# A change to a kernel

A Trainium2 kernel in Tile. Each change is traced through the code before it is run; then its result is given, and at the end why.

## The inputs

From the reference program:

~~~python
D_MODEL = 1024
BATCH = 1
SEQ = 256
DEPTH = 1
HEAD_DIM = 64
N_HEADS_A = 8
WIDTH_A = N_HEADS_A * HEAD_DIM
KV_RANK = 128
N_IDX_HEADS = 4
IDX_DIM = 64
INDEX_TOPK = 256
N_HEADS_B = 8
WIDTH_B = N_HEADS_B * HEAD_DIM
Q_BLOCK = 128
N_BUCKETS = 32
MAX_DISTANCE = 128
N_EXPERTS = 32
TOP_K = 4
D_EXPERT = 1024
SWIGLU_LIMIT = 7.0
SWIGLU_ALPHA = 1.702
MOE_BLOCK = 256
LN_EPS = 1e-5
RMS_EPS = 1e-6
DN_ALPHA = (2 * DEPTH) ** 0.25
DN_BETA = (8 * DEPTH) ** -0.25
COL_SPLITS = (WIDTH_A, KV_RANK, N_IDX_HEADS * IDX_DIM, IDX_DIM, N_IDX_HEADS,
              WIDTH_B, WIDTH_B, WIDTH_B, D_MODEL, D_MODEL)
N_COLS = sum(COL_SPLITS)
kernel_name = "hybrid_dsa_stickbreak_moe_deepnorm"
_drawn_inputs = setup_inputs
def setup_inputs(seed: int = 0) -> dict:
    key = jax.random.key(seed)
    ks = jax.random.split(key, 24)
    L, D, E, F = DEPTH, D_MODEL, N_EXPERTS, D_EXPERT
    def nrm(k, shape, s):
        return jax.random.normal(k, shape, jnp.float32) * s
    col_scale = jnp.concatenate([
        jnp.ones((sum(COL_SPLITS[:7]),), jnp.float32),
        jnp.full((WIDTH_B,), DN_BETA, jnp.float32),
        jnp.ones((2 * D,), jnp.float32)])
    return {
        "x": nrm(ks[0], (BATCH, SEQ, D), 1.0),
        "c": nrm(ks[1], (BATCH, D), 1.0),
        "rel_bias": nrm(ks[2], (N_BUCKETS, N_HEADS_A), 0.5),
        "w_ada": nrm(ks[3], (L, D, 6 * D), 0.5 * D ** -0.5),
        "b_ada": nrm(ks[4], (L, 6 * D), 0.01),
        "w_in": nrm(ks[5], (L, D, N_COLS), D ** -0.5) * col_scale,
        "g_kv": 1.0 + nrm(ks[6], (L, KV_RANK), 0.02),
        "w_uk": nrm(ks[7], (L, KV_RANK, N_HEADS_A, HEAD_DIM), KV_RANK ** -0.5),
        "w_uv": nrm(ks[8], (L, KV_RANK, N_HEADS_A, HEAD_DIM), KV_RANK ** -0.5 * DN_BETA),
        "w_a_out": nrm(ks[9], (L, WIDTH_A, D), WIDTH_A ** -0.5 * DN_BETA),
        "w_b_out": nrm(ks[10], (L, WIDTH_B, D), WIDTH_B ** -0.5 * DN_BETA),
        "w_o": nrm(ks[11], (L, D, D), D ** -0.5 * DN_BETA),
        "ln1_g": 1.0 + nrm(ks[12], (L, D), 0.02),
        "ln1_b": nrm(ks[13], (L, D), 0.01),
        "w_router": nrm(ks[14], (L, D, E), D ** -0.5),
        "b_router": nrm(ks[15], (L, E), 0.01),
        "w_gu": nrm(ks[16], (L, E, D, 2 * F), D ** -0.5),
        "b_gu": nrm(ks[17], (L, E, 2 * F), 0.01),
        "w_dn": nrm(ks[18], (L, E, F, D), F ** -0.5 * DN_BETA),
        "b_dn": nrm(ks[19], (L, E, D), 0.01),
        "ln2_g": 1.0 + nrm(ks[20], (L, D), 0.02),
        "ln2_b": nrm(ks[21], (L, D), 0.01),
    }
def setup_inputs(seed=0):
    import zlib
    import numpy as np
    out = dict(_drawn_inputs(seed))
    spreads = {}
    factors = {'rel_bias': 8.0,
     'b_ada': 8.0,
     'g_kv': 8.0,
     'w_uk': 6.267,
     'w_uv': 4.103,
     'w_a_out': 4.181,
     'ln1_g': 22.683,
     'ln1_b': 42.523,
     'b_router': 200.0,
     'b_gu': 200.0,
     'b_dn': 200.0,
     'ln2_g': 26.686,
     'ln2_b': 48.755,
     'w_b_out': 8.0,
     'w_router': 3.055,
     'w_gu': 4.088,
     'w_dn': 3.631}
    for name, (base, spread) in spreads.items():
        noise = np.random.default_rng([zlib.crc32(name.encode()), seed]).standard_normal(out[name].shape)
        drawn = base * np.exp(spread * noise) if base else spread * noise
        out[name] = __import__('jax').numpy.asarray(drawn.astype(out[name].dtype))
    for name, factor in factors.items():
        out[name] = (out[name] * factor).astype(out[name].dtype)
    return out
~~~

## The kernel

This version passes the check below. Parts that the changes do not touch are left out, as marked.

~~~python
import math
from contextlib import ExitStack
import numpy as np
import concourse.bass as bass
import concourse.tile as tile
from concourse import mybir
from concourse._compat import with_exitstack
F32 = mybir.dt.float32
F32R = mybir.dt.float32r
BF16 = mybir.dt.bfloat16
I32 = mybir.dt.int32
AF = mybir.ActivationFunctionType
ALU = mybir.AluOpType
AX = mybir.AxisListType
S = 256
D = 1024
# ... lines 17 to 21 left out
E = 32
F = 1024
CAP = 128
NB = 32
ALPHA = 2.0 ** 0.25
LN_EPS = 1e-5
RMS_EPS = 1e-6
NEG = -1.0e30
GONE = -3.0e38
LIMIT = 7.0
SW = 1.702
SILU_MAX = float(np.float32(SW * LIMIT / (1.0 + math.exp(-SW * LIMIT))))
def bucket_onehot():
    n = np.maximum(np.arange(384) - 127, 0)
    nf = np.maximum(n, 1).astype(np.float32)
# ... lines 37 to 43 stand in the diff
    def tile(self, shape, dt, name, tag=None):
        self.n += 1
        return self.pool.tile(shape, dt, name=name, tag=self.ids[(self.n - 1) % len(self.ids)])
@with_exitstack
def trunk_kernel(ctx: ExitStack, tc: tile.TileContext, i, out):
    nc = tc.nc
# ... lines 50 to 54 left out
    const = ctx.enter_context(tc.tile_pool(name="const", bufs=1))
    keep = ctx.enter_context(tc.tile_pool(name="keep", bufs=1))
    wring = ctx.enter_context(tc.tile_pool(name="wring", bufs=3))
    hl = ctx.enter_context(tc.tile_pool(name="hl", bufs=4))
    dram = ctx.enter_context(tc.tile_pool(name="dram", bufs=1, space=bass.MemoryType.DRAM))
    ident = const.tile([128, 128], F32, name="ident")
    flip = const.tile([128, 128], F32, name="flip")
    before = const.tile([128, 128], F32, name="before")
    ones = const.tile([128, 128], F32, name="ones")
    iota = const.tile([128, 256], F32, name="iota")
    tok = const.tile([128, 2], F32, name="tok")
    sel = const.tile([128, 32], F32R, name="sel")
    nc.vector.memset(ones, 1.0)
    nc.gpsimd.affine_select(ident, ones, [[-1, 128]], ALU.is_equal, 0.0, base=0, channel_multiplier=1)
    nc.gpsimd.affine_select(flip, ones, [[1, 128]], ALU.is_equal, 0.0, base=-127, channel_multiplier=1)
    nc.gpsimd.affine_select(before, ones, [[1, 128]], ALU.is_gt, 0.0, base=0, channel_multiplier=-1)
    nc.gpsimd.iota(iota, [[1, 256]], base=1, channel_multiplier=0, allow_small_or_imprecise_dtypes=True)
    nc.gpsimd.iota(tok, [[128, 2]], base=1, channel_multiplier=1, allow_small_or_imprecise_dtypes=True)
    sel4 = [const.tile([128, 32], F32, name=f"sel4{q}") for q in range(4)]
    for q in range(4):
        nc.gpsimd.affine_select(sel4[q], ones[:, :32], [[-1, 32]], ALU.is_equal, 0.0, base=-32 * q,
                                channel_multiplier=1)
    nc.gpsimd.tensor_tensor(sel4[0], sel4[0], sel4[1], ALU.add)
    nc.gpsimd.tensor_tensor(sel4[2], sel4[2], sel4[3], ALU.add)
    nc.gpsimd.tensor_tensor(sel, sel4[0], sel4[2], ALU.add)
# ... lines 80 to 85 left out
    def row_load(dst, src, n):
        nc.sync.dma_start(dst, bass.AP(tensor=src.tensor, offset=src.offset, ap=[[0, 128], [1, n]]))
    def bcast_load(pool, src, n, name, tag=None):
        t = pool.tile([128, n], F32, name=name, tag=tag or name)
        row_load(t, src, n)
        return t
    stat_ins = []
    def layer_stats(sp, src, tag):
        st = sp.tile([128, 2, 6], F32, name="st_" + tag, tag="st", bufs=4)
        for a in range(2):
            stat_ins.append(nc.vector.bn_stats(st[:, a, :], src[:, a * 512:(a + 1) * 512]))
# ... lines 97 to 103 stand in the diff
        sq = nc.scalar.activation(rs, mv[:, 1:2], AF.Sqrt, bias=eps_ln)
# ... lines 105 to 116 stand in the diff
        feed["loads"].append((key, src, shape, n, pieces))
    def pump(ahead=NRING):
        while feed["issued"] < len(feed["loads"]) and feed["issued"] - feed["retired"] < ahead:
            key, src, shape, n, pieces = feed["loads"][feed["issued"]]
            w = wring.tile(shape, F32, name="w", tag="w")
            step = shape[1] // pieces
            for k in range(0, shape[1], step):
                nc.sync.dma_start(w[:, k:k + step, :n] if n else w[:, k:k + step], src[:, k:k + step])
# ... lines 125 to 135 left out
    for name, (c0, c1) in cols.items():
        queue_load(name, w_in[:, :, c0:c1], [128, 8, 512], c1 - c0, pieces=2 if name == "kv" else 1)
# ... lines 138 to 142 left out
    for nh in range(2):
        queue_load(("w_o", nh), i["w_o"][0].rearrange("(k p) n -> p k n", p=128)[:, :, nh * 512:(nh + 1) * 512],
# ... lines 145 to 157 left out
    end = {}
    for e, part in order:
        for a in range(2):
            if part < 2:
                c0 = a * F + part * 512
# ... lines 163 to 166 left out
        end[e, part] = len(units) - 1
    parts = {}
    def conv(n):
# ... lines 170 to 173 left out
        if w.shape[1] == 8:
            src = w[:, 2 * q:2 * q + 2, :]
            if key == "kv":
                src = src[:, :, :452]
        else:
            src = w[:, q:q + 1, :]
# ... lines 180 to 191 left out
    sp = ctx.enter_context(tc.tile_pool(name="sp", bufs=1))
    wk = ctx.enter_context(tc.tile_pool(name="wk", bufs=2))
    banks = ctx.enter_context(tc.tile_pool(name="banks", bufs=1, space=PSUM))
    big = Rot(sp, ("g0", "g1", "g2"))
    pj, mm, tp = Rot(banks, ("b0", "b1", "b2")), Rot(banks, ("b3", "b4", "b5")), Rot(banks, ("b6", "b7"))
# ... lines 197 to 201 left out
    for tt in range(2):
        nc.sync.dma_start(x[:, tt, :], i["x"][0, tt * 128:(tt + 1) * 128, :])
    pump()
    psc = tp.tile([128, 8], F32, name="psc", tag="tp")
    nc.tensor.transpose(psc, c8, ident[:8, :8])
    csig = sp.tile([128, 8], F32, name="csig")
    nc.scalar.activation(csig, psc, AF.Sigmoid)
    cs = sp.tile([128, 8], F32, name="cs")
    nc.vector.tensor_mul(cs, csig, psc)
    def pin(ins, j=0):
        if j < 4:
            tc.keep_in_program_order(ins)
    def ada_acc(j, step):
        w = feed["tiles"]["ada", j]
        a = wk.tile([128, 512], F32, name="ada", tag="ada")
        pin(nc.vector.tensor_scalar(a, w[:, 0, :], cs[:, 0:1], None, op0=ALU.mult), j)
        for k in range(1, 8):
            pin(nc.vector.scalar_tensor_tensor(a, w[:, k, :], cs[:, k:k + 1], a, op0=ALU.mult, op1=ALU.add), j)
# ... lines 220 to 223 left out
    psb = tp.tile([128, 4, 12], F32, name="psb", tag="tp")
    for q in range(4):
        nc.tensor.transpose(psb[:, q, :], b12[:, q * 128:(q + 1) * 128], ident[:12, :12])
    bcol = sp.tile([128, 4, 12], F32, name="bcol")
    nc.scalar.copy(bcol[:, :, 0:2], psb[:, :, 0:2])
    nc.scalar.activation(bcol[:, :, 2:4], psb[:, :, 2:4], AF.Copy, bias=1.0)
    def ada_cols(j, mid=()):
        w = feed["tiles"]["ada", j]
        a = wk.tile([128, 512], F32, name="ada", tag="ada")
        pscol[j] = banks.tile([128, 4], F32, name="psa", tag=f"b{j}" if j < 3 else "b6")
        for kh in range(2):
            for g in mid if kh else ():
                low_part(g)
            for k in range(4 * kh, 4 * kh + 4):
                if k == 0:
                    pin(nc.vector.tensor_scalar(a, w[:, 0, :], cs[:, 0:1], None, op0=ALU.mult))
                elif k not in PK:
                    pin(nc.vector.scalar_tensor_tensor(a, w[:, k, :], cs[:, k:k + 1], a, op0=ALU.mult, op1=ALU.add))
            for q in range(4):
                for k in PK:
                    if k // 4 == kh:
                        tc.keep_in_program_order(
                            nc.tensor.matmul(pscol[j][:, q:q + 1], w[:, k, q * 128:(q + 1) * 128], cs[:, k:k + 1],
                                             start=(k == PK[0] and q == 0), stop=False))
        for q in range(4):
            tc.keep_in_program_order(
# ... lines 250 to 256 stand in the diff
        tc.keep_in_program_order(nc.scalar.copy(d, pscol[j][:, q]))
        nc.gpsimd.tensor_add(d, d, bcol[:, q, j])
    pscol = {}
    def ada_rows(j, row, plus, step):
        a = yield from ada_acc(j, step)
        yield
        ps = tp.tile([128, 512], F32, name="psr", tag="tp")
        nc.tensor.matmul(ps, ones, a, start=True, stop=False)
        nc.tensor.matmul(ps, sel[:64, j:j + 1].to_broadcast([64, 128]), b2, start=False, stop=True)
        r = a[0:1, :]
        nc.scalar.activation(r, ps[0:1, :], AF.Copy, bias=plus)
        q = j % 2
        nc.gpsimd.dma_start(modrow[row:row + 1, q * 512:(q + 1) * 512], r)
    sh1 = sp.tile([128, 8], F32, name="sh1")
    sc1 = sp.tile([128, 8], F32, name="sc1")
    hH = sp.tile([128, 8, S], F32R, name="hH")
    hL = sp.tile([128, 8, S], F32R, name="hL")
    xns = sp.tile([128, 2, D], F32, name="xns", tag="gaT")
# ... lines 275 to 294 stand in the diff
    hfs = {}
    def run(g):
        for _ in g:
            pass
    xst = []
    ada_cols(0)
    for tt in range(2):
        xst.append(layer_stats(wk, x[:, tt, :], f"x{tt}"))
    ada_cols(2)
    for tt in range(2):
        mv, rs = xst[tt]
        pin(nc.vector.reciprocal(rs, rs))
        pin(nc.vector.tensor_scalar(xns[:, tt, :], x[:, tt, :], mv[:, 0:1], rs, op0=ALU.subtract, op1=ALU.mult))
# ... lines 308 to 320 left out
    wuk = sp.tile([128, 512], F32, name="wuk", tag="qiT")
# ... lines 322 to 338 left out
    wukT = sp.tile([128, 4, 128], F32, name="wukT")
    pt = tp.tile([128, 4, 128], F32, name="pt", tag="tp")
# ... lines 341 to 363 left out
    def mult_N(n, evac):
# ... lines 365 to 370 left out
        for q in range(2):
            k = 2 * kp + q
            for tt in range(2):
                ts = slice(tt * 128, (tt + 1) * 128)
# ... lines 375 to 389 left out
    qiT = sp.tile([128, 2, S], F32, name="qiT")
# ... lines 391 to 394 left out
    late = {}
# ... lines 396 to 398 left out
    def evac_gate(which, q):
        def f(a, ps):
            if which not in late:
                late[which] = sp.tile([128, 8, S], F32, name=which + "T", tag="gaT" if which == "ga" else "biasT")
# ... lines 403 to 411 left out
        pp = [mm.tile([128, 2, S], F32, name=f"psh{a}", tag="mm") for a in range(2)]
# ... lines 413 to 418 left out
    def rows_T(src, nb):
        pt = tp.tile([128, 4, 128], F32, name="pt", tag="tp")
# ... lines 421 to 426 left out
    def sparse_prepare():
        pts = []
        for tt in range(2):
            pt = tp.tile([128, 4, 128], F32, name="pt", tag="tp")
# ... lines 431 to 433 left out
            ts = slice(tt * 128, (tt + 1) * 128)
# ... lines 435 to 442 left out
        for tt in range(2):
            nk = 128 * (tt + 1)
            dg = slice(nk - 128, nk)
            ts = slice(tt * 128, (tt + 1) * 128)
            sco = sp.tile([128, nk + 8], F32, name=f"sco{tt}")
            nc.gpsimd.memset(sco[:, nk:], NEG)
            pp = [mm.tile([128, 2, S], F32, name=f"psi{a}", tag="mm") for a in range(2)]
# ... lines 450 to 453 left out
            for a in range(2):
                rl = wk.tile([128, 2, S], F32, name="rl", tag="rl")
# ... lines 456 to 466 left out
        for tt in range(2):
# ... lines 468 to 472 left out
        for dst, swap in ((ckT.rearrange("p (a d) -> p a d", a=2), False), (ckR, True)):
            pt = tp.tile([128, 2, 128], F32, name="pt", tag="tp")
# ... lines 475 to 478 left out
        for r in range(TOPK // 8):
            for tt in range(2):
                m8 = wk.tile([128, 8], F32, name="m8", tag="m8", bufs=4)
# ... lines 482 to 485 left out
        for tt in range(2):
# ... lines 487 to 493 left out
    def absorb():
        for q in range(2):
            head_pairs(q, lambda hs, hp: wukT[hs, hp, :], lambda hs, hp: qaT[hs, hp, :], S,
                       lambda hh, ps: nc.scalar.activation(qlT[:, 4 * q:4 * q + 4][:, hh], ps, AF.Copy,
                                                           scale=64.0 ** -0.5))
            yield
    def sparse(q, tt):
        nk = 128 * (tt + 1)
        ts = slice(tt * 128, (tt + 1) * 128)
        lm = big.tile([128, 4, nk], F32, name="lm")
        mx = wk.tile([128, 4], F32, name="mx", tag="mx")
        sums = wk.tile([128, 4], F32, name="sums", tag="sums")
        back = madd[tt][:, ::-1]
        nc.gpsimd.tensor_add(lm, biasT[:, 4 * q:4 * q + 4, :nk], back[:, None, :].to_broadcast([128, 4, nk]))
        for hp in range(2):
            ps = mm.tile([128, 2, S], F32, name="psl", tag="mm")
            for a in range(2):
                h = 4 * q + 2 * hp + a
                nc.tensor.matmul(ps[:, a, :nk], qlT[:, h, ts], ckT[:, S - nk:], start=True, stop=True)
            for a in range(2):
                g = 2 * hp + a
                nc.vector.tensor_tensor_reduce(lm[:, g, :], ps[:, a, :nk], lm[:, g, :], 1.0, GONE,
                                               ALU.add, ALU.max, mx[:, g:g + 1])
        nc.vector.tensor_scalar_mul(mx, mx, -1.0)
        for g in range(4):
            nc.scalar.activation(lm[:, g, :], lm[:, g, :], AF.Exp, bias=mx[:, g:g + 1],
                                 accum_out=sums[:, g:g + 1])
        nc.vector.reciprocal(sums, sums)
        for g in range(4):
            nc.vector.tensor_scalar_mul(lm[:, g, :], lm[:, g, :], sums[:, g:g + 1])
        yield
        yield
        pTs = [rows_T(lm[:, g, :], tt + 1) for g in range(2)]
        yield
        ps = mm.tile([128, 4, 128], F32, name="pso", tag="mm")
        for g in range(4):
            for sb in range(tt + 1):
                nc.tensor.matmul(ps[:, g, :], ckR[:, sb + 1 - tt, :], pTs[g][:, sb, :], start=(sb == 0), stop=(sb == tt))
            if g < 2:
                pTs.append(rows_T(lm[:, 2 + g, :], tt + 1))
            if g == 1:
                yield
        nc.scalar.copy(qlT[:, 4 * q:4 * q + 4, ts], ps)
    def sparse_out():
        late["oaH"] = sp.tile([128, 4, S], F32R, name="oaH", tag="qaT")
        late["oaL"] = sp.tile([128, 4, S], F32R, name="oaL", tag="kv")
        for hq in range(2):
            ps = mm.tile([128, 2, S], F32, name="psoa", tag="mm")
            for b in range(2):
                for a in range(2):
                    h = 4 * hq + 2 * b + a
                    nc.tensor.matmul(ps[a * 64:(a + 1) * 64, b, :], wuv[:, h * 64:(h + 1) * 64], qlT[:, h, :],
                                     start=True, stop=True)
            hs = slice(2 * hq, 2 * hq + 2)
            nc.scalar.copy(late["oaH"][:, hs, :], ps)
            nc.vector.tensor_sub(late["oaL"][:, hs, :], ps, late["oaH"][:, hs, :].bitcast(F32))
            yield
    starts = []
    for tt in range(2):
        nk = 128 * (tt + 1)
        st = sp.tile([128, 4, nk + 1], BF16, name=f"start{tt}")
# ... lines 555 to 557 left out
    def stick(q, tt):
        nk = 128 * (tt + 1)
        pw = nk + 1
        ts = slice(tt * 128, (tt + 1) * 128)
        dg = slice(nk - 128, nk)
        fl = big.tile([128, 4, pw], F32, name="fl")
        be = big.tile([128, 4, nk], F32, name="be")
        nc.gpsimd.memset(fl[:, :, nk:], 0.0)
        def put(hh, ps):
            nc.scalar.activation(fl[:, hh, :nk], ps, AF.Sigmoid, scale=-0.125)
            nc.scalar.activation(be[:, hh, :], ps, AF.Sigmoid, scale=0.125)
        head_pairs(q, lambda hs, hp: qbT[hs, hp, ts], lambda hs, hp: kbT[hs, hp, :nk], nk, put)
        nc.gpsimd.affine_select(fl[:, :, dg], fl[:, :, dg], [[0, 4], [-1, 128]], ALU.is_gt, 1.0,
                                base=0, channel_multiplier=1)
        nc.gpsimd.affine_select(be[:, :, dg], be[:, :, dg], [[0, 4], [-1, 128]], ALU.is_gt, 0.0,
                                base=0, channel_multiplier=1)
        flf = fl.rearrange("p h k -> p (h k)")
        n = 4 * pw
        yield
        nc.vector.tensor_tensor_scan(flf[:, 1:][:, ::-1], flf[:, 1:][:, ::-1], starts[tt][:, :n - 1][:, ::-1],
                                     0.0, op0=ALU.mult, op1=ALU.add)
        nc.vector.tensor_mul(be, be, fl[:, :, 1:])
        yield
        pTs = [rows_T(be[:, g, :], tt + 1) for g in range(2)]
        yield
        ps = mm.tile([128, 2, 128], F32, name="psob", tag="mm")
        for g in range(4):
            h = 4 * q + g
            a = g % 2
            for sb in range(tt + 1):
                nc.tensor.matmul(ps[a * 64:(a + 1) * 64, g // 2, :], vb[:, sb, h * 64:(h + 1) * 64],
                                 pTs[g][:, sb, :], start=(sb == 0), stop=(sb == tt))
            if g < 2:
                pTs.append(rows_T(be[:, 2 + g, :], tt + 1))
            if g == 1:
                yield
        hs = slice(2 * q, 2 * q + 2)
        nc.scalar.copy(obH[:, hs, ts], ps)
        nc.vector.tensor_sub(obL[:, hs, ts], ps, obH[:, hs, ts].bitcast(F32))
    def chain(*gs):
        for g in gs:
            yield from g
            yield
    def rows_of(js, step):
# ... lines 602 to 611 stand in the diff
        for g in list(live):
            try:
                next(g)
            except StopIteration:
                live.remove(g)
# ... lines 617 to 626 left out
    gate1 = bcast_load(sp, modrow[0:1, :], D, "gate1", "qbT")
    l1g = bcast_load(sp, i["ln1_g"], D, "l1g", "kbT")
    l1b = big.tile([128, D], F32, name="l1b")
    row_load(l1b, i["ln1_b"], D)
# ... lines 631 to 636 left out
    sc2 = big.tile([128, D], F32, name="sc2")
    row_load(sc2, modrow[2:3, :], D)
    sh2 = big.tile([128, D], F32, name="sh2")
    row_load(sh2, modrow[1:2, :], D)
# ... lines 641 to 646 left out
    pt = tp.tile([128, 2, 8], F32, name="ptm")
# ... lines 648 to 651 left out
    wm = [sp.tile([128, 8, E], F32, name=f"wm{r}", tag=("ckv", "kiT")[r]) for r in range(2)]
    wsum = sp.tile([128, 2, E], F32, name="wsum", tag="ma0")
    for r in range(2):
        nc.gpsimd.tensor_mul(wm[r], wr, mc[:, r, :, None].to_broadcast([128, 8, E]))
        nc.vector.tensor_reduce(wsum[:, r, :], wm[r].rearrange("p k e -> p e k"), AX.X, ALU.add)
    ps = tp.tile([128, 2, E], F32, name="pss2")
    nc.tensor.matmul(ps, ones, wsum, start=True, stop=False)
    nc.tensor.matmul(ps[:, 0, :], ones[0:1, :], br, start=False, stop=True)
    s2 = sp.tile([128, 2, E], F32, name="s2", tag="sco0")
    nc.scalar.copy(s2[:, 0, :], ps[:, 0, :])
    nc.scalar.mul(s2[:, 1, :], ps[:, 1, :], -1.0)
    gaT, gbT = late["ga"], late["gb"]
    mH = sp.tile([128, 8, S], F32R, name="mH", tag="hH")
    mL = sp.tile([128, 8, S], F32R, name="mL", tag="hL")
    for oH, oL, g, ids in ((late["oaH"], late["oaL"], gaT, (0, 1, 2, 3)), (obH, obL, gbT, (4, 5, 6, 7))):
        pp = [banks.tile([128, 2, S], F32, name=f"psbr{b}", tag=f"b{ids[b]}") for b in range(4)]
        for k in range(4):
            conv(n + LA)
            wh, wl = parts.pop(n)
            for b in range(8):
                bs = slice(b * 128, (b + 1) * 128)
                for m, (l, r) in enumerate(((wh, oH), (wh, oL), (wl, oH))):
# ... lines 674 to 677 left out
        for b in range(4):
            bs = slice(2 * b, 2 * b + 2)
            nc.vector.tensor_mul(g[:, bs, :], g[:, bs, :], pp[b])
            if g is gbT:
                nc.vector.tensor_add(gaT[:, bs, :], gaT[:, bs, :], gbT[:, bs, :])
                nc.scalar.copy(mH[:, bs, :], gaT[:, bs, :])
                nc.vector.tensor_sub(mL[:, bs, :], gaT[:, bs, :], mH[:, bs, :].bitcast(F32))
    biases = sp.tile([128, 2, F], F32R, name="biases", tag="biasT")
    bgu, bds = biases[:, 0, :], biases[:96, 1, :D]
# ... lines 687 to 698 stand in the diff
        for q in range(2):
            k = 2 * kp + q
            for m, (l, r) in enumerate(((mH, wh), (mL, wh), (mH, wl))):
                nc.tensor.matmul(psy[tt, nh], l[:, k, ts], r[:, q, :], start=(k == 0 and m == 0),
                                 stop=(k == 7 and m == 2))
    n_o = n
    psy = {(tt, nh): banks.tile([128, 512], F32, name=f"psy{tt}{nh}", tag=f"b{2 * nh + tt}")
           for nh in range(2) for tt in range(2)}
    for kp in range(4):
        conv(n_o + kp + LA)
        for tt in range(2):
            mult_o(tt, 0, kp)
        parts.pop(n_o + kp)
    conv(n_o + 7)
    for tt in range(2):
        residual(tt, 0)
    nc.scalar.copy(bgu, bg2)
    for a in (32, 96):
        nc.vector.tensor_sub(bgu[a:a + 32, :], bg2[a:a + 32, :], bgu[a:a + 32, :].bitcast(F32))
    nc.scalar.copy(bds, bdn)
    nc.vector.tensor_sub(bds[64:, :], bdn[64:, :], bds[64:, :].bitcast(F32))
    for tt in range(2):
        for kp in range(4):
            mult_o(tt, 1, kp)
    for kp in range(4):
        parts.pop(n_o + 4 + kp)
    n = n_mix
    xT = sp.tile([128, 8, S], F32, name="xT", tag="qlT")
    h2H = sp.tile([128, 2, D], F32R, name="h2H", tag="hH")
    h2L = sp.tile([128, 2, D], F32R, name="h2L", tag="hL")
    posm = sp.tile([128, 2, E], F32, name="posm")
    route = sp.tile([128, 2, E, 4], F32R, name="route")
    gates = sp.tile([128, 2, E], F32, name="gates")
    cnt = sp.tile([1, E + 2], I32, name="cnt")
    routed = sp.tile([128, 2, E], F32, name="routed")
    m8s, lgs, anchor = [], [], []
    ln2 = {}
# ... lines 736 to 748 stand in the diff
            pt = tp.tile([128, 4, 128], F32, name="pt")
# ... lines 750 to 802 stand in the diff
            nc.vector.reciprocal(sg, sg)
            nc.vector.tensor_scalar_mul(gates[:, tt, :], ex, sg)
            rt4 = route[:, tt].rearrange("p e f -> p f e")
            nc.vector.tensor_copy(rt4[:, 0, :], tok[:, tt:tt + 1].to_broadcast([128, E]))
            nc.vector.tensor_copy(rt4[:, 1, :], gates[:, tt, :])
            nc.vector.tensor_sub(rt4[:, 2, :], gates[:, tt, :], rt4[:, 1, :].bitcast(F32))
            nc.vector.tensor_scalar_mul(rt4[:, 3, :], gates[:, tt, :], 0.0)
    def base_sums():
        ps = tp.tile([128, E], F32, name="pscnt")
        for tt in range(2):
            nc.tensor.matmul(ps, ones, routed[:, tt, :], start=(tt == 0), stop=(tt == 1))
        cf = wk.tile([128, E + 2], F32, name="cf", tag="cf")
# ... lines 815 to 818 left out
        gs = sp.tile([128, 2, 3, E], F32, name="gs", tag="wuv")
        for a, f in enumerate((1, 2, 1)):
            nc.gpsimd.tensor_copy(gs[:, :, a, :], route[:, :, :, f].bitcast(F32))
        gT = sp.tile([96, S], F32R, name="gT", tag="sco1")
        ps = tp.tile([96, S], F32, name="psgT")
        for tt in range(2):
            nc.tensor.transpose(ps[:, tt * 128:(tt + 1) * 128], gs[:, tt].rearrange("p a e -> p (a e)"), ident)
        nc.vector.tensor_copy(gT, ps)
        for tt in range(2):
            for nh in range(2):
                ps = tp.tile([128, 512], F32, name="psbd")
                nc.tensor.matmul(ps, gT[:, tt * 128:(tt + 1) * 128], bds[:, nh * 512:(nh + 1) * 512],
                                 start=True, stop=True)
                nc.scalar.copy(acc[:, tt, nh * 512:(nh + 1) * 512], ps)
# ... lines 833 to 851 stand in the diff
        if kp == 0:
            for e in es:
                (XL if low else XH)[e] = sp.tile([128, 8, 128], F32R, name="xl" if low else "xh",
                                                 tag=slots[2 * e % 6 + low])
        src, dst = (h2L, XL) if low else (h2H, XH)
        ps = ms.tile([128, 2, 2, 128], F32, name="psg")
        for q in range(2):
            k = 2 * kp + q
            for tt in range(2):
                nc.tensor.matmul(ps[:, q], src[:, tt, k * 128:(k + 1) * 128], A[:, tt],
                                 start=(tt == 0), stop=(tt == 1))
        for a, e in enumerate(es):
            nc.scalar.copy(dst[e][:, 2 * kp:2 * kp + 2], ps[:, :, a])
    def gather_slots(g):
        A = ONE[g]
        for a, e in enumerate((2 * g, 2 * g + 1)):
            ps = ms.tile([128, 4], F32, name="pss")
            for tt in range(2):
                nc.tensor.matmul(ps, A[:, tt, a, :], route[:, tt, e, :], start=(tt == 0), stop=(tt == 1))
            sl = wk.tile([128, 4], F32, name="sl", tag="sl", bufs=4)
            nc.vector.tensor_copy(sl, ps)
            nc.vector.tensor_add(sl[:, 3:4], sl[:, 1:2], sl[:, 2:3])
            ot = wk.tile([128, S], F32R, name="ot", tag="pT", bufs=4)
            nc.vector.tensor_scalar(ot, iota, sl[:, 0:1], None, op0=ALU.is_equal)
            SL[e], OT[e] = sl, ot
    def mult(n):
        (e, part, a), kp = units[n]
        wh, wl = parts.pop(n)
        if kp == 0:
            P[e, part, a] = (py if part == 2 else pg).tile([128, 512], F32, name="psm")
        ps = P[e, part, a]
# ... lines 883 to 898 left out
        nc.scalar.activation(gm, pa, AF.Silu, scale=SW)
# ... lines 900 to 903 left out
    def act_T(e, half):
# ... lines 905 to 908 left out
        pt = ms.tile([128, 4, 128], F32, name="pta")
        for q in range(4):
            nc.tensor.transpose(pt[:, q, :], uc[:, q * 128:(q + 1) * 128], ident)
        ks = slice(4 * half, 4 * half + 4)
        nc.scalar.copy(AH[e][:, ks], pt)
        nc.vector.tensor_sub(AL[e][:, ks], pt, AH[e][:, ks].bitcast(F32))
    def y_out(e, a):
        ps = P.pop((e, 2, a))
        if a == 0:
            if e % 2:
                YH[e] = sp.tile([128, D], F32R, name="yh", tag="g0")
                YL[e] = sp.tile([128, D], F32R, name="yl", tag="g1")
# ... lines 921 to 923 left out
            nc.vector.tensor_scalar_mul(SL[e][:, 3:4], SL[e][:, 3:4], 1.0 / SW)
        ns = slice(a * 512, (a + 1) * 512)
        g = SL[e][:, 3:4]
        nc.scalar.activation(YH[e][:, ns], ps, AF.Copy, scale=g)
        nc.vector.scalar_tensor_tensor(YL[e][:, ns], ps, g, YH[e][:, ns].bitcast(F32),
                                       op0=ALU.mult, op1=ALU.subtract)
    def combine_half(es, tt, nh):
        ns = slice(nh * 512, (nh + 1) * 512)
        ps = ms.tile([128, 512], F32, name="psc")
        n = 0
        for e in es:
            for y in (YH[e], YL[e]):
                nc.tensor.matmul(ps, OT[e][:, tt * 128:(tt + 1) * 128], y[:, ns],
                                 start=(n == 0), stop=(n == 2 * len(es) - 1))
                n += 1
        return ps
    def combine(es, tt, nh):
        ns = slice(nh * 512, (nh + 1) * 512)
        ps = combine_half(es, tt, nh)
        nc.vector.tensor_add(acc[:, tt, ns], acc[:, tt, ns], ps)
    def add_residual(nh):
        ns = slice(nh * 512, (nh + 1) * 512)
        for tt in range(2):
            a = acc[:, tt, ns]
            nc.vector.tensor_mul(a, a, gate2[:, ns])
# ... lines 949 to 959 stand in the diff
            mv, rs = finish_stats(wk, ost[tt], f"o{tt}")
# ... lines 961 to 967 stand in the diff
        after.setdefault(n, []).append((f, a))
# ... lines 969 to 992 stand in the diff
        for q in range(LA):
            conv(n_mix + q)
    acc = sp.tile([128, 2, D], F32, name="acc", tag="gaT")
    with tc.issue_after(anchor[1].ins), tc.issue_after(anchor[2].ins):
        gate_values()
    job(n_mix + 2, gather_slots, 0)
    job(n_mix + 4, base_sums)
    for n in range(n_mix, len(units)):
        if n == end[E - 2, 1]:
            l2g = bcast_load(sp, i["ln2_g"], D, "l2g", "kbT")
            gate2 = bcast_load(sp, modrow[3:4, :], D, "gate2", "qbT")
            l2b = [bcast_load(sp, i["ln2_b"][:, a * 512:(a + 1) * 512], 512, f"l2b{a}", t)
                   for a, t in enumerate(("wuv", "b2"))]
            ost = [wk.tile([128, 2, 6], F32, name=f"ost{tt}", tag="st", bufs=4) for tt in range(2)]
        conv(n + LA)
        mult(n)
# ... lines 1009 to 1011 left out
    most = nc.values_load(cnt[0:1, E:E + 1], min_val=0, max_val=S)
    with tc.If(most > CAP):
        with tc.For_i(0, E) as e:
            pc = wk.tile([128, 2], F32, name="pc", tag="ss")
            nc.vector.tensor_copy(pc, posm[:, :, bass.ds(e, 1)].rearrange("p a o -> p (a o)"))
            rt = wk.tile([128, 2, 4], F32R, name="rtf", tag="m8", bufs=4)
# ... lines 1018 to 1020 left out
            A = sp.tile([128, 2, 128], F32R, name="Af", tag="qiT")
            for tt in range(2):
                nc.vector.tensor_scalar(A[:, tt, :], iota[:, CAP:CAP + 128], pc[:, tt:tt + 1], None,
# ... lines 1024 to 1044 left out
            for half in range(2):
                pp = []
                for a in range(2):
                    c0 = a * F + half * 512
# ... lines 1049 to 1062 left out
                for q in range(4):
                    pt = ms.tile([128, 128], F32, name="ptf")
                    nc.tensor.transpose(pt, uc[:, q * 128:(q + 1) * 128], ident)
                    nc.vector.tensor_copy(af[:, 4 * half + q, :], pt)
            for a in range(2):
                ns = slice(a * 512, (a + 1) * 512)
# ... lines 1069 to 1079 left out
        for tt in range(2):
# ... lines 1081 to 1102 left out
~~~

## The check

Each version is built for the chip and then run in the instruction-level simulator with its race detector on. The run must end, and the outputs must be finite and agree with the reference within bounds. A version can fail by a data race, a semaphore race, a deadlock, NaN or inf, wrong values, a read of memory that it has not written, or a refusal by the build. The simulator fills memory that was never written with NaN and refuses most reads of bytes that still belong to an earlier tile. Tile gives a tile its slot at its first write; tiles of one tag take their slots in the order in which the code first writes them, while other ready work may be reordered; a deadlock over slots is found when the kernel is built.

## Change 1, to the kernel above

~~~diff
--- before.py
+++ after.py
@@ -37,7 +37,6 @@
     large = 16 + (np.log(nf / np.float32(16)) / np.float32(math.log(8.0)) * np.float32(16)).astype(np.int32)
     b = np.where(n < 16, n, np.minimum(large, NB - 1))
     return (b[None, :] == np.arange(NB)[:, None]).astype(np.float32)
-TUNE = {'sp': 3, 'ab': 9, 'r1': 8, 'nr': 4, 'r2': 20, 's1': 4, 's2': 3, 'sa': 12, 'st': 21, 'PK':(3,7), 't0': 0, 't1': 4, 'g0': 0, 'g1': 1, 'gs': 4, 'c0': 1, 'cs': 4}
 class Rot:
     def __init__(self, pool, ids):
         self.pool, self.ids, self.n = pool, ids, 0
@@ -97,7 +96,7 @@
             if tag[0] == "x":
                 tc.keep_in_program_order(stat_ins[-1])
         return finish_stats(sp, st, tag)
-    def finish_stats(sp, st, tag):
+    def finish_stats(sp, st, tag, late=False):
         mv = sp.tile([128, 2], F32, name="mv_" + tag, tag="mv", bufs=4)
         ins = nc.vector.bn_aggr(mv, st)
         rs = sp.tile([128, 1], F32, name="rs_" + tag, tag="rs", bufs=4)
@@ -105,12 +104,13 @@
         if tag[0] == "x":
             tc.keep_in_program_order(ins)
             tc.keep_in_program_order(sq)
-        else:
+        elif not late:
             nc.vector.reciprocal(rs, rs)
         return mv, rs
-    def norm_affine(dst, src, mv, rs, g, b, tmp):
-        nc.vector.scalar_tensor_tensor(tmp, src, mv[:, 0:1], g, op0=ALU.subtract, op1=ALU.mult)
-        nc.vector.scalar_tensor_tensor(dst, tmp, rs, b, op0=ALU.mult, op1=ALU.add)
+    def norm_affine(dst, src, mv, rs, g, b, tmp, eng=nc.vector):
+        for d, a, s, t, ops in ((tmp, src, mv[:, 0:1], g, (ALU.subtract, ALU.mult)),
+                                (dst, tmp, rs, b, (ALU.mult, ALU.add))):
+            eng.scalar_tensor_tensor(d, a, s, t, op0=ops[0], op1=ops[1])
     NRING = 3
     feed = {"loads": [], "issued": 0, "retired": 0, "tiles": {}}
     def queue_load(key, src, shape, n=None, pieces=1):
@@ -250,7 +250,7 @@
                 nc.tensor.matmul(pscol[j][:, q:q + 1], a[:, q * 128:(q + 1) * 128], ones[:, 0:1],
                                  start=False, stop=q == 3))
         retire(("ada", j))
-    PK = TUNE["PK"]
+    PK = (7,)
     def ada_fin(j, g, dst):
         q = slice(2 * (g % 2), 2 * (g % 2) + 2)
         d = dst[:, 2 * g:2 * g + 2]
@@ -275,20 +275,19 @@
     def modulated(g):
         ada_fin(g // 2, g, sh1)
         ada_fin(2 + g // 2, g, sc1)
-        if True:
-            pt = mm.tile([128, 2, S], F32, name="pt", tag="tp")
-            for q in range(2):
-                k = 2 * g + q
-                for tt in range(2):
-                    nc.tensor.transpose(pt[:, q, tt * 128:(tt + 1) * 128], xns[:, tt, k * 128:(k + 1) * 128], ident)
-            hf = wk.tile([128, 2, S], F32, name="hf", tag="rl")
-            for q in range(2):
-                k = 2 * g + q
-                nc.scalar.activation(hf[:, q, :], pt[:, q, :], AF.Identity, scale=sc1[:, k:k + 1],
-                                     bias=sh1[:, k:k + 1])
-            ks = slice(2 * g, 2 * g + 2)
-            nc.scalar.copy(hH[:, ks, :], hf)
-            hfs[g] = hf
+        pt = mm.tile([128, 2, S], F32, name="pt", tag="tp")
+        for q in range(2):
+            k = 2 * g + q
+            for tt in range(2):
+                nc.tensor.transpose(pt[:, q, tt * 128:(tt + 1) * 128], xns[:, tt, k * 128:(k + 1) * 128], ident)
+        hf = wk.tile([128, 2, S], F32, name="hf", tag="rl")
+        for q in range(2):
+            k = 2 * g + q
+            nc.scalar.activation(hf[:, q, :], pt[:, q, :], AF.Identity, scale=sc1[:, k:k + 1],
+                                 bias=sh1[:, k:k + 1])
+        ks = slice(2 * g, 2 * g + 2)
+        nc.scalar.copy(hH[:, ks, :], hf)
+        hfs[g] = hf
     def low_part(g):
         ks = slice(2 * g, 2 * g + 2)
         pin(nc.vector.tensor_sub(hL[:, ks, :], hfs[g], hH[:, ks, :].bitcast(F32)))
@@ -602,10 +601,9 @@
         for j in js:
             yield from ada_rows(j, j // 2 - 2, 1.0 if j // 2 == 4 else 0.0, step)
             yield
-    T = TUNE
-    at = [(T["sp"], sparse_prepare()), (T["ab"], absorb()), (T["r1"], rows_of((4, 5, 6, 7, 8, 9, 10, 11)[:T["nr"]], T["s1"])), (T["r2"], rows_of((4, 5, 6, 7, 8, 9, 10, 11)[T["nr"]:], T["s2"])),
-          (T["sa"], chain(sparse(0, 0), sparse(0, 1), sparse(1, 0), sparse(1, 1), sparse_out())),
-          (T["st"], chain(stick(0, 0), stick(0, 1), stick(1, 0), stick(1, 1)))]
+    at = [(5, sparse_prepare()), (9, absorb()), (8, rows_of((4, 5, 6, 7), 4)), (19, rows_of((8, 9, 10, 11), 3)),
+          (11, chain(sparse(0, 0), sparse(0, 1), sparse(1, 0), sparse(1, 1), sparse_out())),
+          (18, chain(stick(0, 0), stick(0, 1), stick(1, 0), stick(1, 1)))]
     live = []
     def advance(n):
         live.extend(g for m, g in at if m == n)
@@ -687,12 +685,13 @@
     nc.gpsimd.tensor_scalar_add(bg2[64:, :], bg2[64:, :], 1.0)
     zz = sp.tile([128, 2, D], F32, name="zz", tag="gaT")
     zst = [wk.tile([128, 2, 6], F32, name=f"zst{tt}", tag="st", bufs=4) for tt in range(2)]
+    zbn = {}
     def residual(tt, nh):
         ns = slice(nh * 512, (nh + 1) * 512)
         z = zz[:, tt, ns]
-        nc.vector.tensor_mul(z, psy[tt, nh], gate1[:, ns])
-        nc.vector.scalar_tensor_tensor(z, x[:, tt, ns], ALPHA, z, op0=ALU.mult, op1=ALU.add)
-        nc.vector.bn_stats(zst[tt][:, nh, :], z)
+        pin(nc.vector.tensor_mul(z, psy[tt, nh], gate1[:, ns]), 0 if nh else 4)
+        pin(nc.vector.scalar_tensor_tensor(z, x[:, tt, ns], ALPHA, z, op0=ALU.mult, op1=ALU.add), 0 if nh else 4)
+        zbn[tt, nh] = nc.vector.bn_stats(zst[tt][:, nh, :], z)
     def mult_o(tt, nh, kp):
         wh, wl = parts[n_o + 4 * nh + kp]
         ts = slice(tt * 128, (tt + 1) * 128)
@@ -736,13 +735,16 @@
     def normed(tt):
         z = zz[:, tt, :]
         residual(tt, 1)
-        mv, rs = finish_stats(wk, zst[tt], f"z{tt}")
-        norm_affine(x[:, tt, :], z, mv, rs, l1g, l1b, z)
-        ln2[tt] = layer_stats(wk, x[:, tt, :], f"h{tt}")
-    def h2(tt):
-        z = zz[:, tt, :]
-        norm_affine(z, x[:, tt, :], *ln2[tt], sc2, sh2, z)
-        nc.scalar.copy(h2H[:, tt, :], z)
+        pin(zbn[tt, 1])
+        mv, rs = finish_stats(wk, zst[tt], f"z{tt}", late=True)
+        pin(nc.vector.scalar_tensor_tensor(z, z, mv[:, 0:1], l1g, op0=ALU.subtract, op1=ALU.mult))
+        pin(nc.vector.reciprocal(rs, rs))
+        pin(nc.vector.scalar_tensor_tensor(x[:, tt, :], z, rs, l1b, op0=ALU.mult, op1=ALU.add))
+    def stats2(tt):
+        st = wk.tile([128, 2, 6], F32, name=f"st_h{tt}", tag="st", bufs=4)
+        for a in range(2):
+            pin(nc.vector.bn_stats(st[:, a, :], x[:, tt, a * 512:(a + 1) * 512]))
+        ln2[tt] = finish_stats(wk, st, f"h{tt}", late=True)
     def logits(tt):
         ts = slice(tt * 128, (tt + 1) * 128)
         for g in range(2):
@@ -750,53 +752,71 @@
             for q in range(4):
                 k = 4 * g + q
                 nc.tensor.transpose(pt[:, q, :], x[:, tt, k * 128:(k + 1) * 128], ident)
-            nc.scalar.copy(xT[:, 4 * g:4 * g + 4, ts], pt)
-        ps = mm.tile([E, 128], F32, name="psrt")
+            ins = nc.scalar.copy(xT[:, 4 * g:4 * g + 4, ts], pt)
+        anchor.append(ins)
+        ps = mm.tile([128, E], F32, name="psrt")
         for k in range(8):
-            nc.tensor.matmul(ps, wm[1][:, k, :], xT[:, k, ts], start=(k == 0), stop=(k == 7))
-        lT = wk.tile([E, 128], F32, name="lT", tag="ex")
-        anchor.append(nc.scalar.copy(lT, ps))
-        pt = tp.tile([128, E], F32, name="ptl")
-        nc.tensor.transpose(pt, lT, ident[:E, :E])
-        lgs.append(pt)
+            nc.tensor.matmul(ps, xT[:, k, ts], wm[1][:, k, :], start=(k == 0), stop=(k == 7))
+        lgs.append(ps)
     def choose(tt):
         lg = wk.tile([128, E + 8], F32, name="lg", tag="lg")
         nc.gpsimd.memset(lg[:, E:], NEG)
         mv, rs = ln2[tt]
-        nc.vector.scalar_tensor_tensor(lg[:, :E], s2[:, 1, :], mv[:, 0:1], lgs[tt], op0=ALU.mult, op1=ALU.add)
-        nc.vector.scalar_tensor_tensor(lg[:, :E], lg[:, :E], rs, s2[:, 0, :], op0=ALU.mult, op1=ALU.add)
+        pin(nc.vector.scalar_tensor_tensor(lg[:, :E], s2[:, 1, :], mv[:, 0:1], lgs[tt], op0=ALU.mult, op1=ALU.add))
+        pin(nc.vector.scalar_tensor_tensor(lg[:, :E], lg[:, :E], rs, s2[:, 0, :], op0=ALU.mult, op1=ALU.add))
         lgs[tt] = lg
         m8 = wk.tile([128, 8], F32, name="m8r", tag="m8r")
-        nc.vector.max(m8, lg)
+        pin(nc.vector.max(m8, lg))
         m8s.append(m8)
-        nc.vector.memset(m8[:, 4:], NEG)
+        pin(nc.vector.memset(m8[:, 4:], NEG))
         lr = wk.tile([128, E + 8], F32, name="lr", tag="lr")
-        nc.vector.match_replace(lr, m8, lg, GONE)
-        nc.vector.tensor_scalar(routed[:, tt, :], lr[:, :E], -2.0e38, None, op0=ALU.is_lt)
+        pin(nc.vector.match_replace(lr, m8, lg, GONE))
+        pin(nc.vector.tensor_scalar(routed[:, tt, :], lr[:, :E], -2.0e38, None, op0=ALU.is_lt))
         ps = mm.tile([128, E], F32, name="pspos")
         if tt:
             nc.tensor.matmul(ps, ones, routed[:, 0, :], start=True, stop=False)
         nc.tensor.matmul(ps, before, routed[:, tt, :], start=(tt == 0), stop=True)
-        nc.vector.scalar_tensor_tensor(posm[:, tt, :], ps, 1.0, routed[:, tt, :], op0=ALU.add, op1=ALU.mult)
+        return ps
+    def place(tt, ps):
+        pin(nc.vector.scalar_tensor_tensor(posm[:, tt, :], ps, 1.0, routed[:, tt, :], op0=ALU.add, op1=ALU.mult))
+        for a in range(2):
+            ins = nc.vector.tensor_scalar(A0[:, tt, a, :], iota[:, :128], posm[:, tt, a:a + 1], None,
+                                          op0=ALU.is_equal)
+            pin(ins)
+        return ins
     def split_h(tt):
         z = zz[:, tt, :]
-        nc.vector.tensor_sub(h2L[:, tt, :], z, h2H[:, tt, :].bitcast(F32))
+        nc.gpsimd.tensor_sub(h2L[:, tt, :], z, h2H[:, tt, :].bitcast(F32))
+    A0 = sp.tile([128, 2, 2, 128], F32R, name="A", tag="wukT")
     normed(0)
     logits(0)
     normed(1)
-    last_dve = stat_ins[-1].ins
     logits(1)
-    with tc.issue_after(last_dve):
-        h2(0)
-    choose(0)
-    h2(1)
-    choose(1)
+    stats2(0)
+    stats2(1)
+    pin(nc.vector.scalar_tensor_tensor(zz[:, 1, :], x[:, 1, :], ln2[1][0][:, 0:1], sc2, op0=ALU.subtract, op1=ALU.mult))
+    pin(nc.vector.reciprocal(ln2[0][1], ln2[0][1]))
+    norm_affine(zz[:, 0, :], x[:, 0, :], *ln2[0], sc2, sh2, zz[:, 0, :], eng=nc.gpsimd)
+    nc.scalar.copy(h2H[:, 0, :], zz[:, 0, :])
+    ps = choose(0)
+    pin(nc.vector.reciprocal(ln2[1][1], ln2[1][1]))
+    pin(nc.vector.scalar_tensor_tensor(zz[:, 1, :], zz[:, 1, :], ln2[1][1], sh2, op0=ALU.mult, op1=ALU.add))
+    nc.scalar.copy(h2H[:, 1, :], zz[:, 1, :])
+    ps1 = choose(1)
+    place(0, ps)
+    placed = place(1, ps1)
+    exs = []
+    for tt in range(2):
+        nm = wk.tile([128, 1], F32, name="nm", tag="nm")
+        nc.gpsimd.tensor_scalar_mul(nm, m8s[tt][:, 0:1], -1.0)
+        exs.append(wk.tile([128, E], F32, name="ex", tag="ex"))
+        nc.scalar.activation(exs[tt], lgs[tt][:, :E], AF.Exp, bias=nm)
+    split_h(0)
+    split_h(1)
+    anchor.append(placed)
     def gate_values():
         for tt in range(2):
-            nm = wk.tile([128, 1], F32, name="nm", tag="nm")
-            nc.vector.tensor_scalar_mul(nm, m8s[tt][:, 0:1], -1.0)
-            ex = wk.tile([128, E], F32, name="ex", tag="ex")
-            nc.scalar.activation(ex, lgs[tt][:, :E], AF.Exp, bias=nm)
+            ex = exs[tt]
             nc.vector.tensor_mul(ex, ex, routed[:, tt, :])
             sg = wk.tile([128, 1], F32, name="sg", tag="sg")
             nc.vector.tensor_reduce(sg, ex, AX.X, ALU.add)
@@ -833,19 +853,15 @@
     pg, py, ms = Rot(banks, ("b0", "b1", "b2", "b3")), Rot(banks, ("b4", "b5")), Rot(banks, ("b6", "b7"))
     slots = ("qaT", "kv", "obH", "obL", "qbT", "kbT")
     XH, XL, SL, AH, AL, YH, YL, OT, P, WC = {}, {}, {}, {}, {}, {}, {}, {}, {}, {}
-    ONE = {}
+    ONE = {0: A0}
     def gather(g):
-        es = (2 * g, 2 * g + 1)
-        A = ONE[g] = sp.tile([128, 2, 2, 128], F32R, name="A", tag="qiT" if g % 2 else "wukT")
-        for tt in range(2):
-            for a, e in enumerate(es):
-                ins = nc.vector.tensor_scalar(A[:, tt, a, :], iota[:, :128], posm[:, tt, e:e + 1], None,
-                                              op0=ALU.is_equal)
-        if g == 0:
-            with tc.issue_after(ins.ins):
-                split_h(0)
-                split_h(1)
-            anchor.append(ins)
+        ONE[g] = sp.tile([128, 2, 2, 128], F32R, name="A", tag="qiT" if g % 2 else "wukT")
+        with tc.issue_after(placed.ins):
+            for tt in range(2):
+                for a in range(2):
+                    e = 2 * g + a
+                    nc.vector.tensor_scalar(ONE[g][:, tt, a, :], iota[:, :128], posm[:, tt, e:e + 1], None,
+                                            op0=ALU.is_equal)
     def gather_rows(g, low, kp):
         es = (2 * g, 2 * g + 1)
         A = ONE[g]
@@ -949,11 +965,12 @@
             nc.vector.scalar_tensor_tensor(a, x[:, tt, ns], ALPHA, a, op0=ALU.mult, op1=ALU.add)
     def last_half(e, nh):
         ns = slice(nh * 512, (nh + 1) * 512)
-        for tt in range(2):
-            ps = combine_half((e,), tt, nh)
-            t = wk.tile([128, 512], F32, name="t", tag="rl")
-            nc.vector.tensor_mul(t, ps, gate2[:, ns])
-            nc.vector.tensor_add(acc[:, tt, ns], acc[:, tt, ns], t)
+        y = wk.tile([128, 512], F32, name="ylast", tag="rl")
+        nc.vector.scalar_tensor_tensor(y, P.pop((e, 2, nh)), SL[e][:, 3:4], gate2[:, ns], op0=ALU.mult, op1=ALU.mult)
+        for tt in range(2):
+            ps = ms.tile([128, 512], F32, name="psc")
+            nc.tensor.matmul(ps, OT[e][:, tt * 128:(tt + 1) * 128].bitcast(F32), y, start=True, stop=True)
+            nc.vector.tensor_add(acc[:, tt, ns], acc[:, tt, ns], ps)
             nc.vector.bn_stats(ost[tt][:, nh, :], acc[:, tt, ns])
     def output():
         for tt in range(2):
@@ -961,7 +978,8 @@
             z = sp.tile([128, D], F32, name=f"z{tt}", tag="obH" if tt else "qaT")
             for nh in range(2):
                 ns = slice(nh * 512, (nh + 1) * 512)
-                norm_affine(z[:, ns], acc[:, tt, ns], mv, rs, l2g[:, ns], l2b[nh], z[:, ns])
+                norm_affine(z[:, ns], acc[:, tt, ns], mv, rs, l2g[:, ns], l2b[nh], z[:, ns],
+                            eng=nc.vector if nh or tt else nc.gpsimd)
                 nc.sync.dma_start(out[0, tt * 128:(tt + 1) * 128, ns], z[:, ns])
     after = {}
     def job(n, f, *a):
@@ -969,24 +987,26 @@
     for e in range(E):
         for half in range(2):
             job(end[e, half], act, e, half)
-        job(end[e - 1, 2] + T["t0"] if e else end[e, 0] + 2, act_T, e, 0)
-        job(min(end[e, 1] + T["t1"], end[e, 2] - 8), act_T, e, 1)
-        job(end[e, 2] - 4, y_out, e, 0)
-        job(end[e, 2], y_out, e, 1)
+        job(end[e - 1, 2] + 0 if e else end[e, 0] + 2, act_T, e, 0)
+        job(min(end[e, 1] + 5, end[e, 2] - 8), act_T, e, 1)
+        if e < E - 1:
+            job(end[e, 2] - 4, y_out, e, 0)
+            job(end[e, 2], y_out, e, 1)
         if e % 2 == 1 and e + 1 < E:
-            b = end[e, 0] + T["g0"]
+            b = end[e, 0] + 0
             job(b, gather, (e + 1) // 2)
             for q in range(8):
-                job(b + T["g1"] + T["gs"] * q // 2, gather_rows, (e + 1) // 2, q // 4, q % 4)
-            job(b + T["g1"] + T["gs"] * 4, gather_slots, (e + 1) // 2)
+                job(b + 1 + 4 * q // 2, gather_rows, (e + 1) // 2, q // 4, q % 4)
+            job(b + 1 + 4 * 4, gather_slots, (e + 1) // 2)
             for q in range(4):
-                job(end[e, 2] + T["c0"] + T["cs"] * q // 2, combine, (e - 1, e), q % 2, q // 2)
+                job(end[e, 2] + 2 + 4 * q // 2, combine, (e - 1, e), q % 2, q // 2)
     for q in range(4):
         job(end[E - 2, 2] + 1, combine, (E - 2,), q % 2, q // 2)
     for nh in range(2):
         job(end[E - 2, 2] + 2 + nh, add_residual, nh)
+    job(end[E - 1, 2] - 5, lambda: nc.vector.tensor_scalar_mul(SL[E - 1][:, 3:4], SL[E - 1][:, 3:4], 1.0 / SW))
+    for nh in range(2):
         job(end[E - 1, 2] - 4 + 4 * nh, last_half, E - 1, nh)
-    gather(0)
     for q in range(8):
         gather_rows(0, q // 4, q % 4)
     with tc.issue_after(anchor[2].ins):
~~~

### Trace

1. Hunks in order.
 - `TUNE` is deleted and its values inlined. sp goes 3→5, r2 20→19, sa 12→11, st 21→18, t1 4→5, c0 1→2, and PK (3,7)→(7,).
 - `finish_stats` gains `late`; `norm_affine` gains `eng`.
 - `modulated` is only dedented.
 - `residual` pins nh=1 and stores `zbn`.
 - `normed`, `stats2`, `logits`, `choose`, `place` and `split_h` are rewritten: mm banks b3-b5, tags mv/rs/st/lg/m8r/ex, and `A0` in tag wukT.
 - `gate_values` reads `exs`. `gather` no longer makes group 0.
 - `last_half` replaces y_out plus combine for expert 31. `output` moves one part to GpSimd. Job times shift.

2. PK=(7,). In `ada_cols`, trip kh=0 runs k=0..3 on VectorE and issues no matmul. Trip kh=1 adds k=4,5,6, then issues four matmuls for k=7. `start=(k == PK[0] and q == 0)` is true once, on column 0. Does that spoil columns 1..3? The Trainium skill (PSUM) says the first flagged matmul clears the bits of the whole bank over the written quadrants, so the unflagged columns overwrite. The later `a` matmuls add. All eight k terms are present once.

3. Ring timing of the generators, with one `next` per n. `sparse` has five segments and `chain` yields at each end, so the starts are 11, 16, 21, 26. `lm` is last read in segment four: 14, 19, 24, 29. `stick` starts at 18, 23, 28, 33; `fl` is last read at +1 and `be` at +3.
 Slots of `big`: lm0 g1 (11), lm1 g2 (16), fl0 g0 and be0 g1 (18), lm2 g2 (21, lm1 done at 19), fl1 g0 and be1 g1 (23, be0 done at 21), lm3 g2 (26), fl2 g0 and be2 g1 (28, be1 done at 26), fl3 g2 and be3 g0 (33). Each predecessor has its last read earlier in code order, so no cycle over slots arises.

4. mm tiles held over a yield: pso from 14 to 15, 19 to 20, 24 to 25, 29 to 30; psob from 21 to 22, 26 to 27, 31 to 32, and once more after 35 in the fourth `stick`. At n=21 sparse takes two psl and stick then takes psob; psob is read at 22 before three more mm allocations by these generators. The pT tiles: sparse finishes reading at 20, and stick takes its first pair later in that same step. Both fit.

5. Does `sparse` at 11 still come after `sparse_prepare`, now started at 5, has written `madd` and `ckR`? And does `rows_of` at 19 find its `("ada", 8)` tile loaded? The yields of `sparse_prepare` and the load order stand in lines left out. The printed lines show neither a violation nor a proof, so this remains a residual doubt.

6. `late=True` skips the reciprocal. Is each rs inverted once before use? For z, `pin(nc.vector.reciprocal(rs, rs))` stands before the x write. For h0, the reciprocal precedes `norm_affine` and choose(0). For h1, it precedes the second zz[:,1] operation and choose(1). For x, the existing reciprocal remains. For o, `late` is False, so it is inverted inside. Every use sees the inverse, and the pins follow code order, so they oppose no data dependence.

7. `logits`: `matmul(ps, xT[:, k, ts], wm[1][:, k, :])` gives [128 tokens, 32] summed over 8 k, which is the former result transposed, so dropping the PE transpose is right. psrt now lives until `choose`. mm slots: psrt0 A, psrt1 A+1, pspos0 A+2, pspos1 A again. psrt0 is read by the first instruction of choose(0), before pspos1 is written. If A is b3, psrt0 waits for psy[1,1], which residual(1,1) reads without needing logits. `choose` reads one PSUM input, `lgs[tt]`, the others being SBUF; `place` reads `ps` likewise.

8. `anchor`: index 0 and 1 from the logits copies, index 2 from `anchor.append(placed)`. Both later uses, `anchor[1]` and `anchor[2]`, exist and point backwards. A0 is written in place(0) and place(1) for a=0,1, all four [128] blocks, before gather_rows(0). `ONE = {0: A0}` supplies it. Its 2048 bytes per partition equal wukT's. gather(2) is the next user of that tag, after gather_slots(0) at n_mix+2.

9. GpSimd work: scalar_tensor_tensor on x, mv, sc2, sh2, zz; tensor_sub into h2L; nm; and the output part for tt=0, nh=0. All operands are SBUF tiles, so the rule that GpSimd cannot reach PSUM holds. An F32R output from GpSimd already appears in `sel`. Whether GpSimd offers scalar_tensor_tensor the Trainium skill does not say; its elementwise ops and pointer scalars give no printed ground for a refusal. The in-place pair touches the same partitions, and Tile orders it.

10. `exs`: the two ex and two nm tiles fit bufs=2, and lT no longer uses tag ex. lg is written by choose before Exp, and gate_values multiplies by `routed`. zz is last read by split_h, and `acc` in the same tag gaT is first written later, in base_sums.

11. `last_half` for e=31. By n=end-4 the units end-7..end-4 have filled P[31,2,0], and n=end fills a=1. SL[31][:,3:4] is scaled by 1/SW at end-5, once, because y_out no longer runs for 31. Value: y = P·gate·gate2, then OTᵀ·y is added to acc. add_residual has already multiplied acc by gate2, after combine of expert 30 at end[30,2]+1. So gate2 is applied once to each term. Matmul types: `OT...bitcast(F32)` and F32 `y`, both 4-byte, 512 columns, one bank. gate2 was loaded at end[E-2,1].

12. Shifted jobs. combine runs at end+2, +4, +6, +8; the next y_out is about 20 units on if experts take 24 units in turn. gather_slots takes two more ot tiles at about `end[e, 1]` + 1, making four live, equal to bufs=4. act_T(e,1) is still capped at `end[e, 2] - 8`, ahead of the second half's first use.

13. Weighing: the printed code yields no fault on any schedule. The riskiest new access is the longer-lived psrt0 in the mm ring, closed by `lgs[tt]` being consumed in the first line of choose(0) before pspos1. The doubts left are step 5's unseen yields and the GpSimd scalar_tensor_tensor. The forecast is that the version passes.

Verdict before the run: it passes the check (chance of passing: 80 in 100).

### Result

The version was refused by the build.

~~~text
ValueError: I-2530: Engine Pool is invalid for TensorScalarPtr instruction. Must be DVE. A scalar_tensor_tensor runs only on the Vector engine (DVE), and the compiler refuses the program. Use nc.vector.scalar_tensor_tensor
  line 1120, in kernel: trunk_kernel(tc, args, out)
  line 799, in trunk_kernel: norm_affine(zz[:, 0, :], x[:, 0, :], *ln2[0], sc2, sh2, zz[:, 0, :], eng=nc.gpsimd)
  line 113, in norm_affine: eng.scalar_tensor_tensor(d, a, s, t, op0=ops[0], op1=ops[1])
~~~

## Trying a fix

The build refuses a Pool `TensorScalarPtr`: `scalar_tensor_tensor` exists only on the Vector engine. Change 1 gave `norm_affine` the parameter `eng` and calls `eng.scalar_tensor_tensor` for both passes; the call on `zz[:, 0, :]` passes `eng=nc.gpsimd` and its first pass is refused. `output` has the same slip: for tt=0, nh=0 its condition selects `nc.gpsimd`, which the build would meet later. A repair that keeps both passes on GpSimd has to supply the same subtract, multiply, multiply, add in a form GpSimd takes. The kernel already runs `tensor_tensor`, and `tensor_mul` with a `to_broadcast` operand, on GpSimd. Splitting each pass there into two `tensor_tensor` calls, inside `norm_affine`, mends both callers and keeps the work off VectorE; choosing `nc.vector` would undo the offload.

~~~diff
--- before.py
+++ after.py
@@ -108,8 +108,12 @@
             nc.vector.reciprocal(rs, rs)
         return mv, rs
-    def norm_affine(dst, src, mv, rs, g, b, tmp, eng=nc.vector):
+    def norm_affine(dst, src, mv, rs, g, b, tmp, eng=None):
         for d, a, s, t, ops in ((tmp, src, mv[:, 0:1], g, (ALU.subtract, ALU.mult)),
                                 (dst, tmp, rs, b, (ALU.mult, ALU.add))):
-            eng.scalar_tensor_tensor(d, a, s, t, op0=ops[0], op1=ops[1])
+            if eng is None:
+                nc.vector.scalar_tensor_tensor(d, a, s, t, op0=ops[0], op1=ops[1])
+            else:
+                eng.tensor_tensor(d, a, s[:, 0:1].to_broadcast(list(d.shape)), ops[0])
+                eng.tensor_tensor(d, d, t, ops[1])
     NRING = 3
     feed = {"loads": [], "issued": 0, "retired": 0, "tiles": {}}
@@ -980,5 +984,5 @@
                 ns = slice(nh * 512, (nh + 1) * 512)
                 norm_affine(z[:, ns], acc[:, tt, ns], mv, rs, l2g[:, ns], l2b[nh], z[:, ns],
-                            eng=nc.vector if nh or tt else nc.gpsimd)
+                            eng=None if nh or tt else nc.gpsimd)
                 nc.sync.dma_start(out[0, tt * 128:(tt + 1) * 128, ns], z[:, ns])
     after = {}
~~~

No `scalar_tensor_tensor` reaches GpSimd from either caller. Each pass keeps its operand order, and all operands are SBUF tiles; the broadcast column expands to 1024 or 512 elements to match the destination. No tile or slot is added. In-place `d` depends only on its own earlier write, which Tile orders. The risks are a refusal of the broadcast form and a second fault hidden behind the build stop, such as the unseen yields behind the new start times. Passing is likelier than not. Chance of passing: 77 in 100.

The patched version passed the check.

The run confirms that the check accepts the program once both GpSimd uses of the fused form are split; it tests neither call's patch alone, and the patched version was not run on a chip. The patch cures the fault for the check and adds no ordering. It gives up the fused form on GpSimd: each offloaded call issues four Pool instructions instead of two. No other printed place needs mending.

## Why change 1 failed

The rule that decides the case comes from the build's message: the fused scalar-tensor-tensor form belongs to the Vector engine alone, whatever memory its operands lie in. Before the change `norm_affine` had `nc.vector` written into both of its lines, so no caller could choose another engine.

On a chip. The build refuses this version, so no program exists and nothing reaches a chip.

The trace in hindsight. Step 9 went wrong. It said that "elementwise ops and pointer scalars give no printed ground for a refusal" and so closed on the absence of a rule, as if any elementwise form exists on GpSimd. Step 13 kept this as a leftover doubt. Its sentence that the printed code "yields no fault on any schedule" was false for the same reason, and so was its forecast that the version passes.

The printed kernel gave a warning, though not the rule. Every printed `scalar_tensor_tensor` before the change stands on `nc.vector`. What its printed lines put on `nc.gpsimd`, apart from a `dma_start`, is `tensor_tensor`, `tensor_add`, `tensor_mul`, `tensor_copy`, `tensor_scalar_add`, `memset`, `iota` and `affine_select`. The `eng` parameter thus brought, as far as the printed lines show, the first use of that form on Pool, and needed its own legality check.

The F32R precedent in `sel` that step 9 cites concerns an output dtype and says nothing of this instruction. Steps 7 and 13 are loose in one place: the read of psrt0 is the first VectorE instruction of `choose(0)`, not its first instruction or line, since `nc.gpsimd.memset(lg[:, E:], NEG)` stands before it. Their conclusion that psrt0 is read before pspos1 is written is unaffected.

The pass of the patched version also shows that the new start times, left as a doubt in step 5, raise no fault in this check.

To carry over. When a change moves an instruction to another engine, or passes the engine as a parameter, check that this exact instruction form is allowed there. In this build `scalar_tensor_tensor` is refused on Pool, although `tensor_tensor`, `tensor_mul` and `tensor_add` are accepted there.
